# A change to a kernel

A Trainium2 kernel in Tile. Each change is traced through the code before it is run; then its result is given, and at the end why.

## The inputs

From the reference program:

~~~python
D_MODEL = 1024
BATCH = 1
SEQ = 512
DEPTH = 1
CHUNK = 128
A_GROUPS = 8
A_WIDTH = 1024
A_GROUP_DIM = A_WIDTH // A_GROUPS
N_HEADS = 8
N_KV_HEADS = 2
HEAD_DIM = 128
IDX_HEADS = 8
IDX_DIM = 64
TOPK_MAX = 256
Q_BLOCK = 128
ROPE_THETA = 500000.0
ROT_DIM = HEAD_DIM // 4
IDX_ROT_DIM = IDX_DIM // 4
D_FF = -(-8 * D_MODEL // (3 * 256)) * 256
EPS = 1e-6
NEG_INF = -1e30
IN_SIZES = (A_WIDTH, A_WIDTH, N_HEADS * HEAD_DIM, N_KV_HEADS * HEAD_DIM,
            N_KV_HEADS * HEAD_DIM, IDX_HEADS * IDX_DIM, IDX_DIM, IDX_HEADS,
            D_MODEL, D_MODEL)
IN_COLS = sum(IN_SIZES)
kernel_name = "hybrid_gated_gmlp_dsa_block"
_drawn_inputs = setup_inputs
def setup_inputs(seed: int = 0) -> dict:
    key = jax.random.key(seed)
    ks = jax.random.split(key, 24)
    f32 = jnp.float32
    nrm = lambda k_, shape, scale: jax.random.normal(k_, shape, f32) * scale
    d = D_MODEL
    x = jax.random.normal(ks[0], (BATCH, SEQ, d), f32)
    c = jax.random.normal(ks[1], (BATCH, d), f32)
    offset = jax.random.randint(ks[2], (BATCH, 1), 0, 1024, dtype=jnp.int32)
    positions = offset + jnp.arange(SEQ, dtype=jnp.int32)[None, :]
    return {
        "x": x,
        "c": c,
        "positions": positions,
        "w_ada": nrm(ks[3], (DEPTH, d, 6 * d), 0.5 * d ** -0.5),
        "b_ada": nrm(ks[4], (DEPTH, 6 * d), 0.02),
        "norm1_g": 1.0 + nrm(ks[5], (DEPTH, d), 0.02),
        "w_in": nrm(ks[6], (DEPTH, d, IN_COLS), d ** -0.5),
        "gmlp_ln_g": 1.0 + nrm(ks[7], (DEPTH, A_WIDTH), 0.02),
        "gmlp_ln_b": nrm(ks[8], (DEPTH, A_WIDTH), 0.02),
        "gmlp_w_s": nrm(ks[9], (DEPTH, A_GROUPS, CHUNK, CHUNK), 0.5 * CHUNK ** -0.5),
        "gmlp_b_s": 1.0 + nrm(ks[10], (DEPTH, A_GROUPS, CHUNK), 0.02),
        "idx_k_ln_g": 1.0 + nrm(ks[11], (DEPTH, IDX_DIM), 0.02),
        "idx_k_ln_b": nrm(ks[12], (DEPTH, IDX_DIM), 0.02),
        "w_proj_a": nrm(ks[13], (DEPTH, A_WIDTH, d), A_WIDTH ** -0.5),
        "w_proj_b": nrm(ks[14], (DEPTH, N_HEADS * HEAD_DIM, d), (N_HEADS * HEAD_DIM) ** -0.5),
        "w_out": nrm(ks[15], (DEPTH, d, d), d ** -0.5),
        "norm2_g": 1.0 + nrm(ks[16], (DEPTH, d), 0.02),
        "w_ffn_in": nrm(ks[17], (DEPTH, d, 2 * D_FF), d ** -0.5),
        "w_ffn_out": nrm(ks[18], (DEPTH, D_FF, d), D_FF ** -0.5),
        "final_norm_g": 1.0 + nrm(ks[19], (d,), 0.02),
    }
def setup_inputs(seed=0):
    import zlib
    import numpy as np
    out = dict(_drawn_inputs(seed))
    spreads = {}
    factors = {'b_ada': 2.858,
     'norm1_g': 8.0,
     'gmlp_ln_g': 8.0,
     'gmlp_ln_b': 8.0,
     'gmlp_b_s': 8.0,
     'idx_k_ln_g': 8.0,
     'idx_k_ln_b': 8.0,
     'norm2_g': 8.0,
     'final_norm_g': 2.837}
    for name, (base, spread) in spreads.items():
        noise = np.random.default_rng([zlib.crc32(name.encode()), seed]).standard_normal(out[name].shape)
        drawn = base * np.exp(spread * noise) if base else spread * noise
        out[name] = __import__('jax').numpy.asarray(drawn.astype(out[name].dtype))
    for name, factor in factors.items():
        out[name] = (out[name] * factor).astype(out[name].dtype)
    return out
~~~

## The kernel

This version passes the check below. Parts that the changes do not touch are left out, as marked.

~~~python
import math
from collections import deque
from contextlib import ExitStack
import concourse.bass as bass
import concourse.tile as tile
from concourse import mybir
from concourse._compat import with_exitstack
F32 = mybir.dt.float32
F32R = mybir.dt.float32r
I32 = mybir.dt.int32
AF = mybir.ActivationFunctionType
OP = mybir.AluOpType
AX = mybir.AxisListType
S = 512
D = 1024
DFF = 2816
# ... lines 17 to 23 left out
def block_kernel(ctx: ExitStack, tc: tile.TileContext, x, positions, w_ada, b_ada, w_in,
# ... lines 25 to 27 left out
    T, V, A, P, SY = nc.tensor, nc.vector, nc.scalar, nc.gpsimd, nc.sync
    ctx.enter_context(tc.manual_schedule())
    base = ctx.enter_context(tc.tile_pool(name="base", bufs=1))
    psum = ctx.enter_context(tc.tile_pool(name="psum", bufs=1, space=bass.MemoryType.PSUM))
    x, out = x[0], out[0]
    w_ada, w_in, w_ffn_in, w_ffn_out = w_ada[0], w_in[0], w_ffn_in[0], w_ffn_out[0]
    w_pa, w_pb, w_o = w_proj_a[0], w_proj_b[0], w_out[0]
    def bank(k, name="bank"):
        return psum.tile([128, 512], F32, name=name, tag=f"b{k}", bufs=1)
    def f(ap):
        return ap.bitcast(F32)
    def rows_bcast(vec, n):
        return bass.AP(tensor=vec.tensor, offset=vec.offset, ap=[[0, 128], [1, n]])
    def mm3(o, wl, rl, start, stop, **kw):
        (wh, wlo), (rh, rlo) = wl, rl
        T.matmul(o, wh, rh, start=start, stop=False, **kw)
        T.matmul(o, wh, rlo, start=False, stop=False, **kw)
        T.matmul(o, wlo, rh, start=False, stop=stop, **kw)
    stream, wseq, chunk = [], [], {}
    st = dict(prep=0, limit=1 << 30)
    RAWB = 3
    mrot = [0]
    def add_w(src, kts, c0, n, lo=None, where=None):
        stream.append(dict(kind="w", src=src, kts=kts, c0=c0, n=n, lo=lo or V, where=where))
        wseq.append(len(stream) - 1)
        return len(stream) - 1
    def add_m(dma, fn, early=False, mid=True):
        stream.append(dict(kind="m", fn=fn, dma=dma, early=early, mid=not early and mid))
        return len(stream) - 1
    def issue(i):
        e = stream[i]
        if e["kind"] == "m" and e["early"]:
            k = mrot[0]
            mrot[0] += 1
            raw = s2pair(k % 8, F32).rearrange("p a n -> p (a n)")
        elif e["kind"] == "m" and e["mid"]:
            raw = mid.tile([128, 1024], F32, name="mraw", tag=e["mid"], bufs=1)
        else:
            raw = base.tile([128, 1024], F32, name="raw", tag="raw", bufs=RAWB)
        e["raw"] = raw
        if e["kind"] == "m":
            e["dma"](raw)
            return
        k0, nk, n = e["kts"][0], len(e["kts"]), e["n"]
        src = e["src"][k0 * 128:(k0 + nk) * 128, :]
        e["view"] = lambda t: t[:, :nk * n].rearrange("p (j n) -> p j n", j=nk)
        v = e["view"](raw)
        o = 0
        for c0, cn in (e["c0"] if isinstance(e["c0"], tuple) else ((e["c0"], n),)):
            SY.dma_start(v[:, :, o:o + cn], src[:, c0:c0 + cn].rearrange("(j p) n -> p j n", p=128))
            o += cn
# ... lines 79 to 85 left out
            hi = base.tile([128, 1024], F32R, name="hi", tag="hi", bufs=3)
            lo = base.tile([128, 1024], F32R, name="lo", tag="lo", bufs=3)
# ... lines 88 to 93 left out
            V.tensor_copy(hi[:, :m], e["raw"][:, :m])
# ... lines 95 to 99 left out
            e["lo"].tensor_sub(lo[:, :m], e["raw"][:, :m], f(hi[:, :m]))
        chunk[i] = (e["view"](hi), e["view"](lo))
    def ensure(upto):
        upto = min(upto, len(stream) - 1, st["limit"] - 1)
        while True:
            for i in range(st["prep"], min(st["prep"] + 16, len(stream), st["limit"])):
                if "raw" in stream[i]:
                    continue
                if room(i):
                    issue(i)
                elif stream[i]["kind"] == "w" or not stream[i]["mid"]:
                    break
            if st["prep"] > upto:
                break
            prep(st["prep"])
            st["prep"] += 1
# ... lines 116 to 123 left out
    def get(i, ahead=2):
        k = wseq.index(i)
        ensure(wseq[min(k + ahead, len(wseq) - 1)])
        return chunk[i]
# ... lines 128 to 137 left out
    mid = mid_stack.enter_context(tc.tile_pool(name="mid", bufs=1))
    ffn = []
    def s2pair(k, dt=F32R, name="s2"):
        return base.tile([128, 2, S], dt, name=f"{name}{k}", tag=f"S2_{k}", bufs=1)
    wa = w_ada.rearrange("(p j) n -> p j n", j=8)
    accw = mid.tile([128, 2, 2, 256], F32, name="accw", tag="P0", bufs=1)
    UNITS = tuple((k, 1) for k in range(8))
# ... lines 145 to 151 left out
    def mod_w(u):
        k0, nk = UNITS[u]
        n = 128 * nk
        nj = 4 // nk
        for j0 in range(0, 8, nj):
# ... lines 157 to 163 left out
            def fn(raw, j0=j0):
                v = raw.rearrange("p (j s n) -> p j s n", j=nj, s=2)
                for j in range(nj):
                    mac(accw[:, u % 2, :, :n], v[:, j], j0 + j, j0 + j == 0, u > 1)
            yield dma, fn
    acc = {}
    def mod_sec(sec):
        for half in range(2):
            for q in range(4):
                def dma(raw, half=half, q=q):
                    v = raw.rearrange("p (j n) -> p j n", j=2)
                    SY.dma_start(v, wa[:, 2 * q:2 * q + 2, sec * D + half * 512:sec * D + (half + 1) * 512])
                def fn(raw, half=half, q=q):
                    if q == 0:
                        acc[sec, half] = base.tile([128, 512], F32, name="acc", tag="acc", bufs=2)
                    v = raw.rearrange("p (j n) -> p j n", j=2)
                    for j in range(2):
                        mac(acc[sec, half], v[:, j], 2 * q + j, q == 0 and j == 0)
                    if q == 3:
                        ah = None
                        if sec == 5:
                            return
                        if sec == 2:
                            ah = t512("ah", F32R)
                            al = base.tile([128, 512], F32R, name="al", tag="acc", bufs=2)
                            V.tensor_copy(ah, acc[sec, half])
                            V.tensor_sub(al, acc[sec, half], f(ah))
                            acc[sec, half] = al
                        sec_done.append((sec, half, tick[0] + 2, ah))
                yield dma, fn
    def group(src, c0, n=256, K=8, mods=None, pool=False, where=None, nm=1, mraw="A2"):
        ids = []
        for k0 in range(0, K, 4):
            ids.append(add_w(src, list(range(k0, min(K, k0 + 4))), c0, n,
                             P if pool == 2 or pool and k0 % 8 == 0 else V, where.pop(0) if where else None))
            for _ in range(nm if isinstance(nm, int) else nm[k0 // 4]):
                m = next(mods, None) if mods is not None else None
                if m is not None:
                    add_m(*m, mid=mods is mm_ and mraw)
        return ids
    W1M, W1 = [], []
    mods1 = [mod_w(u) for u in range(len(UNITS))]
    for c in "00w11w22w33w44w55w66w77w":
        if c == "w":
            W1.append(add_w(w_in, [len(W1)], ((3072, 256), (2048, 512)), 768, "later"))
        else:
            W1M.append(add_m(*next(mods1[int(c)]), True))
    W_Q = [group(w_in, 3584 + 256 * g) for g in range(2)]
    W_VKI = [add_w(w_in, kts, ((3328, 256), (4096, 72)), 328) for kts in ([0, 1, 2], [3, 4, 5], [6, 7])]
    W_Q += [group(w_in, 2048 + 256 * g) for g in range(2, 4)]
    def mods_mid():
        for sec in (2, 3, 4):
            yield from mod_sec(sec)
    mm_ = mods_mid()
    W_AV = [group(w_in, 1024 + 256 * g, pool=True) for g in range(4)]
    W_AU = [group(w_in, 256 * g, pool=2) for g in range(4)]
    W_GA, W_PA = [], []
    for g in range(4):
        W_GA.append(group(w_in, 4168 + 256 * g, mods=mm_, pool=2))
        W_PA.append(group(w_pa, 256 * g, mods=mm_, pool=2))
    W_GB = [group(w_in, 5192 + 256 * g, pool=2 * (g == 1), mods=mm_ if g > 1 else None, mraw=False) for g in range(4)]
    stream[W_GB[1][0]]["lo"] = V
    W_PB = [group(w_pb, 256 * g, mods=mm_, nm=((0, 1), (1, 1), (1, 0), (0, 0))[g], mraw="k_hi") for g in range(4)]
    W_O = [add_w(w_o, [k0, k0 + 1], 512 * h, 512, V, where) for h, k0, where in
           ((0, 4, ("S2_0", "S2_1")), (0, 6, ("S2_4", "S2_5")), (1, 4, ("S2_2", "S2_3")), (1, 6, ("S2_6", "S2_7")))]
    mg = mod_sec(5)
# ... lines 230 to 237 stand in the diff
    xt = []
    for i in range(4):
        t = base.tile([128, D], F32, name=f"x{i}", tag=f"X{i}", bufs=1)
        SY.dma_start(t, x[i * 128:(i + 1) * 128, :])
        xt.append(t)
        if i == 0:
            SY.dma_start(cst[:, 0:128], consts[:, 0:128])
            issue(W1M[0])
    issue(W1M[1])
    A.activation(cs, cs, AF.Silu)
    posi = mid.tile([128, 128], I32, name="posi", tag="A0", bufs=1)
    P.dma_start(posi, positions)
# ... lines 250 to 253 left out
    P.memset(mhalf, -0.5)
    P.memset(ones, 1.0)
    V.tensor_copy(onesr, ones)
    def t512(name, dt=F32):
        return base.tile([128, 512], dt, name=name, tag="t512", bufs=3)
    def rstd(dst, src, n, scale):
        P.tensor_scalar(dst, src, scale, EPS, op0=OP.mult, op1=OP.add)
        P.tensor_tensor(dst, dst, mhalf[:, :n], op=OP.pow)
    def split(hi, lo, src):
        A.activation(hi, src, AF.Copy)
        V.tensor_sub(lo, src, f(hi))
# ... lines 265 to 267 left out
    ch = chain.append
    ch(lambda: V.tensor_copy(posf, posi))
    ch(lambda: V.tensor_scalar(ang, posf, freq, None, op0=OP.mult))
    ch(lambda: V.tensor_scalar(nl, ang, float(1.0 / (2 * math.pi)), MAGIC, op0=OP.mult, op1=OP.add))
    ch(lambda: V.tensor_scalar(nl, nl, -MAGIC, None, op0=OP.add))
    ch(lambda: V.tensor_scalar(nh, nl, MAGIC * 2048.0, None, op0=OP.add))
    ch(lambda: V.tensor_scalar(nh, nh, -MAGIC * 2048.0, None, op0=OP.add))
    ch(lambda: V.tensor_sub(nl, nl, nh))
    for pi, which in ((0, nh), (0, nl), (1, nh), (1, nl), (2, nh), (2, nl), (3, nh)):
        ch(lambda pi=pi, which=which: V.scalar_tensor_tensor(ang, which, -TWO_PI[pi], ang, op0=OP.mult, op1=OP.add))
    for cmp, sgn in ((OP.is_gt, -1.0), (OP.is_lt, 1.0)):
        ch(lambda cmp=cmp, sgn=sgn: V.tensor_scalar(t0, ang, -sgn * math.pi, sgn * 2 * math.pi, op0=cmp, op1=OP.mult))
        ch(lambda: V.tensor_add(ang, ang, t0))
    ch(lambda: V.tensor_scalar(ang, ang, 3.1415925, -3.1415925, op0=OP.min, op1=OP.max))
    ch(lambda: V.scalar_tensor_tensor(nl, ang, -1.0, ang, op0=OP.mult, op1=OP.max))
    ch(lambda: V.tensor_scalar(nl, nl, -1.0, math.pi / 2, op0=OP.mult, op1=OP.add))
    sn = mid.tile([128, 4, 128], F32, name="sn", tag="A2", bufs=1)
    tab = {"i": mid.tile([128, 2, S], F32, name="tab_i", tag="G2", bufs=1),
           "q": mid.tile([128, 2, S], F32, name="tab_q", tag="G3", bufs=1)}
    P.memset(tab["i"][:, 0], 1.0)
    P.memset(tab["i"][:, 1], 0.0)
    def sines():
        A.activation(sn[:, 0:3:2], nl[:, None, :].to_broadcast([128, 2, 128]), AF.Sin)
        A.activation(sn[:, 1], ang, AF.Sin, scale=-1.0)
        A.activation(sn[:, 3], ang, AF.Sin)
    def table_dma(kind, b):
        o = slice(b * 128, (b + 1) * 128)
        for h in range(2):
            if kind == "q":
                P.dma_start(tab["q"][h * 16:(h + 1) * 16, :, o], sn[b * 32:b * 32 + 16, 2 * h:2 * h + 2, :])
            else:
                for q in range(2):
                    P.dma_start(tab["i"][q * 64 + h * 8:q * 64 + h * 8 + 8, :, o],
# ... lines 301 to 307 left out
    for b_ in (bsc1, bsc2):
        V.tensor_scalar(b_, b_, 1.0, None, op0=OP.add)
    V.tensor_mul(bsc1, bsc1, n1c)
    Gc = base.tile([128, 2, 16], F32, name="Gc")
    gate_b = {1: base.tile([128, D], F32, name="gate1b", tag="gate", bufs=1)}
    def sec_tasks(flush=False, one=False):
        tick[0] += 1
        while sec_done:
# ... lines 316 to 318 left out
            sec, half, t, ah = sec_done[0]
# ... lines 320 to 348 left out
        return next((u for u, (k0, _) in enumerate(UNITS) if k0 == kt), None)
# ... lines 350 to 373 left out
        A.activation(hT[kt][0], pt, AF.Identity, scale=g, bias=sh)
        hf = hfs[kt] = t512("hf")
        A.activation(hf, pt, AF.Identity, scale=g, bias=sh)
# ... lines 377 to 382 left out
        A.activation(junk, xt[i], AF.Square, accum_out=ss1[:, i:i + 1])
# ... lines 384 to 412 left out
    for kt in range(8):
        hi, lo = chunk[W1[kt]]
# ... lines 415 to 418 left out
        wl = [(hi[:, 0, m * 128:(m + 1) * 128], lo[:, 0, m * 128:(m + 1) * 128]) for m in range(6)]
        hh, hl = hT[kt]
        kw = dict(skip_group_check=True)
# ... lines 422 to 448 left out
    def rope_a(key, v, kind, m, t0=0):
# ... lines 450 to 494 left out
        for tk in range(4):
            A.activation(kit[:, tk], pv[tk][:, 256:320], AF.Copy)
        for tk in range(4):
# ... lines 498 to 500 left out
        for tk in range(4):
# ... lines 502 to 504 left out
        for tk in range(4):
# ... lines 506 to 508 left out
        for tk in range(4):
# ... lines 510 to 516 left out
        for tk in range(4):
            T.transpose(kp[0][:, tk * 128:(tk + 1) * 128], kin[:, tk], ident)
    def ki_a():
        p = kp[0]
        kr.append(mid.tile([128, S], F32, name="kr", tag="A1", bufs=1))
        A.activation(kr[0], p, AF.Identity, scale=igc, bias=ibc)
# ... lines 523 to 553 left out
        P.affine_select(d, d, pattern=[[-1, 128]], compare_op=OP.is_ge, fill=fill, base=0, channel_multiplier=1)
# ... lines 555 to 567 left out
    def run_bg(us):
        while bg and us > 0:
            cost, fn = bg.popleft()
            fn()
            us -= cost
    def opt_b(ids, K, rhs, banks, evac, per_chunk=None, post=None, midway=None, step=None, ahead=2, t0=0):
        pb = [bank(b, "pb") for b in banks]
        for i in ids:
# ... lines 576 to 578 left out
            kts = stream[i]["kts"]
# ... lines 580 to 595 left out
    def opt_a_mm(o, tk, hi, lo, kts, lhs, K, first=True):
        for j, kt in enumerate(kts):
            a = tuple(t[:, tk * 128:(tk + 1) * 128] for t in lhs[kt])
            mm3(o, a, (hi[:, j], lo[:, j]), kt == 0 and first, kt == K - 1, skip_group_check=True)
# ... lines 600 to 631 left out
        for fn in QT.get(s, []):
# ... lines 633 to 692 left out
        bg.append((0.5, lambda i=i: topk_end(i)))
# ... lines 694 to 697 left out
        pb = [bank2(b, "pav") for b in nbanks()]
# ... lines 699 to 776 left out
    AS = {}
# ... lines 778 to 847 left out
    def at_T(u):
        i, hp = aun[u]
        pt, _ = AS["p", u]
        th = mid.tile([128, 4, 2, 128], F32R, name="th", tag="A2", bufs=1)
# ... lines 852 to 865 left out
    def at_pv(u):
        i, hp = aun[u]
        th, tl = AS["t", u]
# ... lines 869 to 924 left out
    for i in range(4):
        xt[i] = base.tile([128, D], F32, name=f"xr{i}", tag=f"X{i}", bufs=1)
        P.dma_start(xt[i], x[i * 128:(i + 1) * 128, :])
    mT, om, ow, oraw = {}, {}, {}, {}
    OM = {"A11": 0, "S1": 1, "S2": 2, "A12": 3, "S3": 0, "S4": 1, "A22": 2}
    OW = {"B11": ("k_lo", "A3"), "T1": ("v_hi", "v_lo"), "T2": ("G0", "G1"), "T4": ("k_lo", "A3")}
    def o_issue(*which):
        for name, kh, h, tag in (("B11", 0, 0, "A1"), ("B12", 0, 1, "A0"), ("B22", 1, 1, "A2"), ("B21", 1, 0, "k_hi")):
# ... lines 933 to 936 left out
    def o_w(key, src):
        if key in OW:
            ow[key] = tuple(mid.tile([128, 2, S], F32R, name="ow", tag=t, bufs=1) for t in OW[key])
        else:
            ow[key] = tuple(base.tile([128, 2, S], F32R, name=t, tag=t, bufs=3) for t in ("hi", "lo"))
# ... lines 942 to 944 left out
    def m_block(key):
        k, th = {"A11": (0, 0), "S2": (0, 0), "S3": (0, 0), "A21": (0, 1), "S1": (0, 1), "S4": (0, 1),
                 "A12": (2, 0), "A22": (2, 1)}[key]
        return part[0][:, k:k + 2, th * 256:(th + 1) * 256]
    def o_m(key):
        om[key] = tuple(base.tile([128, 2, 256], F32R, name="om", tag=f"S1_{OM[key] + 8 * e}", bufs=1) for e in range(2))
# ... lines 951 to 953 left out
            V.tensor_add(m_block("S1"), m_block("A21"), m_block("A22"))
# ... lines 955 to 980 left out
        for fn in O_STEPS.pop(0):
# ... lines 982 to 992 left out
    def resid(p, c0, n, slot, tk, gate):
        cs_ = slice(c0, c0 + n)
        t = t512("rt")
        V.tensor_mul(t[:, :n], p, gate[:, cs_])
        V.tensor_add(xt[tk][:, cs_], xt[tk][:, cs_], t[:, :n])
        A.activation(t[:, :n], xt[tk][:, cs_], AF.Square, scale=1.0 / 32, accum_out=ss2[:, tk, slot:slot + 1])
    def row_rstd(tk):
        V.tensor_reduce(r2[:, tk:tk + 1], ss2[:, tk], op=OP.add, axis=AX.X)
        P.tensor_tensor(r2[:, tk:tk + 1], r2[:, tk:tk + 1], mhalf[:, :1], op=OP.pow)
    HB = {}
# ... lines 1003 to 1006 left out
        for tk in (2 * half, 2 * half + 1):
# ... lines 1008 to 1012 left out
    def norm2_T(half):
        for kh in range(2):
            HB[kh, half] = [base.tile([128, 4, 256], F32R, name="h2", tag=f"S2_{(kh * 2 + half) * 2 + e}", bufs=1)
# ... lines 1016 to 1019 left out
            else:
                h2f["t", kh, 1] = [base.tile([128, 2, 256], F32, name="h2f", tag=f"S1_{kh * 2 + q}", bufs=1)
# ... lines 1022 to 1039 left out
    NQ = 18
    sraw, sw = {}, {}
    def s_issue(q):
        if q >= NQ:
            return
        c0 = (2 + q // 2) * 256 + (DFF if q % 2 else 0)
        sraw[q] = []
        both = ffn[0].tile([128, 2, 4, 2, 128], F32, name="raw", tag="E2", bufs=1) if q == -2 else None
        for kh in range(2):
# ... lines 1049 to 1051 left out
                t = ffn[0].tile([128, 4, 2, 128], F32, name="raw", tag="F0" if q > 0 else "E5", bufs=1)
            else:
                t = base.tile([128, 4, 2, 128], F32, name="raw", tag="raw", bufs=RAWB)
# ... lines 1055 to 1057 left out
    def s_pair(q, n):
        if q % 2 == 0:
            return (base.tile([128, 4, 2, 128], F32R, name="hi", tag="hi", bufs=3),
                    base.tile([128, 4, 2, 128], F32R, name="lo", tag="lo", bufs=3))
# ... lines 1062 to 1064 left out
        return tuple(base.tile([128, 4, 2, 128], F32R, name="sx", tag=f"S2_{2 + e}", bufs=1) for e in range(2))
    def s_prep(q):
# ... lines 1067 to 1070 left out
        A11, A21, A12, A22 = ra[:, :, 0], ra[:, :, 1], rb[:, :, 0], rb[:, :, 1]
        def a0():
            d["A"] = tuple(base.tile([128, 4, 128], F32R, name="sa", tag="acc", bufs=2) if q == -2 else
                           base.tile([128, 4, 128], F32R, name="sa", tag=f"S1_{4 + 2 * (q % 2) + e}", bufs=1)
                           for e in range(2))
# ... lines 1076 to 1079 left out
            V.tensor_sub(d["A"][1], A11, f(d["A"][0]))
# ... lines 1081 to 1097 left out
            V.tensor_sub(d["D"][1], rb, f(d["D"][0]))
        return [(a0, d0a, d0b), (a1, d1a, d1b), (a2, d2), (a3, d3)]
    def seed(Z, ZB, dst, src):
        Z[dst] = [bank(ZB[dst][e], "po") for e in range(2)]
        for e in range(2):
            A.activation(Z[dst][e], Z[src][e], AF.Copy)
    def keep(Z, src, tag):
        Z["s", src] = [t512("ps") if tag is None else base.tile([128, 512], F32, name="ps", tag=tag, bufs=2)
# ... lines 1106 to 1112 left out
    def oprod(k, ka, kw, start):
        if start:
            O[k] = [bank(OB[k][e], "po") for e in range(2)]
        (ah, al), (wh, wl) = om[ka], ow[kw]
        for e in range(2):
            o = slice(e * 128, (e + 1) * 128)
            for j in range(2):
                mm3(O[k][e], (ah[:, j, o], al[:, j, o]), (wh[:, j], wl[:, j]), start and j == 0, j == 1,
                    skip_group_check=True)
# ... lines 1122 to 1144 left out
    ffn.append(ctx.enter_context(tc.tile_pool(name="ffn", bufs=1)))
# ... lines 1146 to 1149 left out
    for half in range(2):
        for h in range(2):
# ... lines 1152 to 1186 left out
            else:
# ... lines 1188 to 1194 left out
                row_rstd(2)
                row_rstd(3)
# ... lines 1197 to 1200 left out
    gate_b[2] = base.tile([128, D], F32, name="gate2b", tag="gate", bufs=1)
    P.dma_start(gate_b[2], rows_bcast(b_ada[0, 5 * D:6 * D], D))
    gq, gz = {}, []
    def gtile(m):
        if m not in gq:
            if m < 12:
                gq[m] = base.tile([128, S], F32, name="gq", tag=f"S1_{m + 8 if m < 8 else m - 8}", bufs=1)
            else:
                n = 4 if m < 20 else 2
                t = ffn[0].tile([128, n, S], F32, name="gq", tag=("E5", "E6", "F1")[(m - 12) // 4], bufs=1)
                for e in range(n):
                    gq[m + e] = t[:, e]
                gz.append(t)
        return gq[m]
    fs = {}
    def f_evac(g):
        def ev(pb):
            for m in range(2):
                fs[m] = t512("fs")
                A.activation(fs[m], pb[m], AF.Silu)
        return ev
    def fu_evac(g):
        def ev(pb):
            for m in range(2):
                V.tensor_mul(gtile(2 * g + m), fs[m], pb[m])
# ... lines 1226 to 1228 left out
    def t_diff(q, *ns):
        b11, b21, b12, b22 = (h2f["t", kh, th][q] for th in range(2) for kh in range(2))
        for n in ns:
            V.tensor_sub(*((b11, b12, b11), (b12, b22, b12), (b22, b22, b11), (b21, b21, b22))[n])
    def t_split(n):
        kh, th = ((0, 0), (1, 1), (0, 1), (1, 0))[n - 1]
        t = ffn[0].tile([128, 2, 4, 256], F32R, name="tb", tag=("E2", "E4", "E3", "E7")[n - 1], bufs=1)
        for q in range(2):
            split(t[:, 0, 2 * q:2 * q + 2], t[:, 1, 2 * q:2 * q + 2], h2f["t", kh, th][q])
        TB[n] = (t[:, 0], t[:, 1])
    mgl = list(mg)
    mgr = []
    def last_mod(k):
        if k % 2 == 0:
            t = ffn[0].tile([128, 2, 1024], F32, name="mraw", tag="E6", bufs=1)
            mgr[:] = [t[:, 0], t[:, 1]]
            for e in range(2):
                mgl[k + e][0](mgr[e])
        mgl[k][1](mgr[k % 2])
    def last_gate():
        t = ffn[0].tile([128, 4, S], F32R, name="ahl", tag="E6", bufs=1)
        for half in range(2):
            ah, al = t[:, 2 * half], t[:, 2 * half + 1]
            split(ah, al, acc[5, half])
# ... lines 1253 to 1272 stand in the diff
            m = KC[len(gT)]
# ... lines 1274 to 1346 stand in the diff
        for w in range(2):
            for ci, i in enumerate(W_F[w]):
                hi, lo = chunk[i]
                for j, kt in enumerate(stream[i]["kts"]):
                    for m in range(2):
                        cc = slice(m * 128, (m + 1) * 128)
                        mm3(pf[w][m][:, o], (hi[:, j, cc], lo[:, j, cc]), tuple(t[:, j] for t in HB[ci, half]),
                            kt + half == 0, kt == 7, skip_group_check=True)
                if half == 0 and w == 1 and ci == 0:
                    low = norm2_T(1)
                    for fn in low[:3]:
                        fn()
# ... lines 1359 to 1371 left out
                    t_split(4)
    def sprod(o, wb, hb, start):
        (wh, wl), (bh, bl) = wb, hb
        for j in range(4):
            mm3(o, (wh[:, j], wl[:, j]), (bh[:, j], bl[:, j]), start and j == 0, j == 3, skip_group_check=True)
    left = []
    for q in range(-2, NQ):
        g, u = 2 + q // 2, q % 2
        d = sw[q]
        s_issue(q + 2)
        pre = s_prep(q + 1)
        half_of = lambda t, e: tuple(v[:, :, e] for v in t)
# ... lines 1384 to 1391 stand in the diff
        else:
            fs[0], fs[1] = t512("fs"), t512("fs")
            dst = fs
        cur = dict(fs)
        def out_direct(m, p, u=u, dst=dict(enumerate([dst[0], dst[1]])), cur=cur):
            if u:
                V.tensor_mul(dst[m][:, t0], cur[m][:, t0], p)
            else:
                A.activation(dst[m][:, t0], p, AF.Silu)
        def out_late(m, u=u, dst=dict(enumerate([dst[0], dst[1]])), cur=cur):
            if u:
                V.tensor_mul(dst[m][:, t1], dst[m][:, t1], cur[m][:, t1])
            else:
                A.activation(dst[m][:, t1], dst[m][:, t1], AF.Silu)
        pre[0][0]()
        sprod(R[0], d["A"], HB[0, 0], True)
        A.activation(R[1], R[0], AF.Copy)
        for fn in pre[0][1:]:
            fn()
# ... lines 1411 to 1422 stand in the diff
        sprod(R[0], A12, HB[1, 0], False)
        if not u:
            out_direct(0, R[0])
        sprod(R[2], S3_, TB[3], False)
        A.activation(ps[1], R[2], AF.Copy)
        pre[3][0]()
        pre[3][1]()
        if u:
            out_direct(0, R[0])
        V.tensor_add(dst[1][:, t1], R[3], ps[1])
        sprod(R[1], S4_, HB[1, 1], False)
        out_late(1)
        V.tensor_add(dst[0][:, t1], R[1], ps[0])
        sprod(R[2], A22, TB[4], False)
        out_late(0)
        left.append(lambda fn=out_direct, p=R[2]: fn(1, p))
        if 1 <= q <= 8:
            last_mod(q - 1)
        if q == 9:
            last_gate()
        if q == 10:
# ... lines 1444 to 1452 stand in the diff
            for k in range(2):
# ... lines 1454 to 1598 stand in the diff
def _constants():
    import numpy as np
    return np.concatenate([np.eye(128), np.triu(np.ones((128, 128)))], axis=1).astype(np.float32)
def _freqs():
    import numpy as np
    k = np.zeros((4, 32), np.float32)
    k[:, :16] = (500000.0 ** (-np.arange(0, 32, 2) / 32)).astype(np.float32)
    return k.reshape(128, 1)
def kernel(**inputs):
    import numpy as _np
    import concourse.bacc as _bacc
    import concourse.tile as _tile
# ... lines 1611 to 1623 left out
    for name in _INS:
        a = _np.ascontiguousarray(given[name])
        arrays[f"in_{name}_dram"] = a
        args.append(nc.dram_tensor(f"in_{name}_dram", a.shape, _mybir.dt.from_np(a.dtype), kind="ExternalInput").ap())
    for i, (shape, dtype) in enumerate(_OUTS):
        dt = _mybir.dt.from_np(_np.dtype(dtype))
        args.append(nc.dram_tensor(f"out_{i}_dram", shape, dt, kind="ExternalOutput").ap())
# ... lines 1631 to 1633 left out
    got = tuple(r.results[0][f"out_{i}_dram"] for i in range(len(_OUTS)))
    return got[0]
~~~

## The check

Each version is built for the chip and then run in the instruction-level simulator with its race detector on. The run must end, and the outputs must be finite and agree with the reference within bounds. A version can fail by a data race, a semaphore race, a deadlock, NaN or inf, wrong values, a read of memory that it has not written, or a refusal by the build. The simulator fills memory that was never written with NaN and refuses most reads of bytes that still belong to an earlier tile. Tile gives a tile its slot at its first write; tiles of one tag take their slots in the order in which the code first writes them, while other ready work may be reordered; a deadlock over slots is found when the kernel is built. The race detector takes semaphore waits and drains, with what follows from them, as order. Queue order serves between TensorE's matmuls and transposes, except in the row-tile case below; on another engine it does not order a compute instruction's write after an earlier compute instruction's read, whatever the distance. It also counts as data races, when nothing orders them, two engines on one PSUM bank and 32-partition quadrant, reads included; two matmuls from different row tiles of one tiling mode into one bank and quadrant; and two Pool instructions in which different Q7 cores both read or both write the same 16 partitions, the cores being counted from each operand's start partition. A wait on an engine's compute instruction covers its earlier compute instructions. Most reads of SBUF or PSUM bytes last written under another tensor's name are refused, padding included.

## Change 1, to the kernel above

~~~diff
--- before.py
+++ after.py
@@ -230,8 +230,42 @@
     wh = ["E5", "E6", "E0", "E1"]
     W_F = [group(w_ffn_in, c, where=wh) for c in (0, DFF)]
     st["limit"] = len(stream)
-    KZ, KC = (list(range(12, 16)), list(range(16, 20))), list(range(12)) + [20, 21]
-    W_FO = [[add_w(w_ffn_out, KC[k:k + 2], 512 * h, 512) for k in range(0, len(KC), 2)] for h in range(2)]
+    KZ, KC = (list(range(4, 8)) + list(range(12, 16)), list(range(8, 12)) + list(range(16, 20))), [0, 1, 2, 3, 20, 21]
+    dram = ctx.enter_context(tc.tile_pool(name="dram", bufs=1, space=bass.MemoryType.DRAM))
+    wsum = {n: dram.tile([1024, 512], F32, name=f"wsum{n}") for n in (1, 2, 3, 4)}
+    W_Z = {}
+    def add_z(key):
+        W_Z[key] = []
+        for c in range(4):
+            if key in wsum:
+                src, k0, c0 = wsum[key], 2 * c, 0
+            else:
+                src, k0, c0 = w_ffn_out, KZ[key[0]][2 * c], key[1] * 512
+            W_Z[key].append(add_w(src, [k0, k0 + 1], c0, 512))
+    def add_fo(h):
+        return [add_w(w_ffn_out, KC[k:k + 2], 512 * h, 512) for k in range(0, len(KC), 2)]
+    for key in ((0, 0), 1, 2, (1, 0), 3, 4):
+        add_z(key)
+    W_FO = [add_fo(0)]
+    add_z((1, 1))
+    W_FO.append(add_fo(1))
+    def wsum_steps():
+        for c in range(4):
+            o = slice(256 * c, 256 * c + 256)
+            def blk(kh, h, c=c):
+                k = KZ[kh][2 * c] * 128
+                return w_ffn_out[k:k + 256, 512 * h:512 * h + 512]
+            def put(n, src, o=o):
+                P.dma_start(wsum[n][o], src)
+            def add(n, src, o=o):
+                P.dma_start(wsum[n][o], src, accum_op=OP.add)
+            yield lambda: (put(1, blk(0, 0)), put(3, blk(0, 1)))
+            yield lambda: (add(1, blk(0, 1)), add(3, blk(1, 1)))
+            yield lambda: put(2, wsum[1][o])
+            yield lambda: add(2, blk(1, 1))
+            yield lambda: put(4, wsum[2][o])
+            yield lambda: add(4, blk(1, 0))
+    wsteps = list(wsum_steps())
     assert next(mm_, None) is None
     sec_done = []
     tick = [0]
@@ -1253,20 +1287,14 @@
             acc[5, half] = al
             sec_done.append((5, half, 0, ah))
     gT = {}
-    GHOME = ["E1", None, "E3", None, "E0", None, ("S1_4", "S1_5"), ("S1_6", "S1_7"), "S2_2", "S2_3", "E7", None,
-             "S2_4", "S2_5"]
+    GHOME = ["E3", None, "E7", None, "E0", None]
     spare = []
     def g_home(n):
         h = GHOME[n]
         if h is None:
             return spare.pop()
-        if isinstance(h, tuple):
-            return [base.tile([128, S], F32R, name="gs", tag=t, bufs=1) for t in h]
-        if h[0] == "S":
-            t = base.tile([128, 2, S], F32R, name="gs", tag=h, bufs=1)
-        else:
-            t = ffn[0].tile([128, 4, S], F32R, name="gs", tag=h, bufs=1)
-            spare.append((t[:, 2], t[:, 3]))
+        t = ffn[0].tile([128, 4, S], F32R, name="gs", tag=h, bufs=1)
+        spare.append((t[:, 2], t[:, 3]))
         return t[:, 0], t[:, 1]
     def g_split(upto):
         while len(gT) < min(upto, len(KC)):
@@ -1274,73 +1302,46 @@
             hi, lo = g_home(len(gT))
             split(hi, lo, gq[m])
             gT[m] = (hi, lo)
-    zr, zw, za = {}, {}, {}
-    ZW = {"T1": ("E2", "E4"), "T2": ("E1", "E3"), "T3": ("E0", "E7"), "T4": ("E2", "E4"), "B22": ("E1", "E3")}
-    ZA = {"A11": 0, "S1": 4, "S2": 6, "A12": 0, "S3": 4, "S4": 6, "A22": 0}
-    def z_issue(name):
-        kh, h = {"B11": (0, 0), "B12": (0, 1), "B21": (1, 0), "B22": (1, 1)}[name]
-        for c in range(2):
-            if name == "B11" or name == "B12" and c == 0:
-                t = base.tile([128, 2, S], F32, name="raw", tag="raw", bufs=RAWB)
-                ts = [t]
-            elif name == "B12":
-                ts = [ffn[0].tile([128, 2, S], F32, name="zraw", tag="F0", bufs=1)]
-            elif name == "B22":
-                ts = [base.tile([128, 2, S], F32, name="zraw", tag=f"S2_{2 + c}", bufs=1)]
-            else:
-                ts = [base.tile([128, 1, S], F32, name="zraw", tag=f"S1_{4 + 2 * c + e}", bufs=1) for e in range(2)]
-            k = KZ[kh][2 * c]
-            for t in ts:
-                n = t.shape[1]
-                SY.dma_start(t, w_ffn_out[k * 128:(k + n) * 128, h * 512:h * 512 + 512].rearrange("(j p) n -> p j n", p=128))
-                k += n
-            zr[name, c] = ts
-    def z_parts(ts, *others):
-        o = 0
-        for t in ts:
-            n = t.shape[1]
-            yield (t,) + tuple(x_[:, o:o + n] for x_ in others)
-            o += n
-    def w_hi(key, c, src):
-        if key in ZW:
-            t = ffn[0].tile([128, 2, 2, S], F32R, name="zw", tag=ZW[key][c], bufs=1)
-            zw[key, c] = (t[:, 0], t[:, 1])
+    za = {}
+    ZA = {"A11": (("S2_0", "S2_1"), "E2"), "S1": ("E4", ("S2_4", "S2_5")), "S2": ("E3", ("S2_6", "S2_7")),
+          "A12": ("E7", "E0"), "S3": ("E1", ("S2_2", "S2_3")), "A22": ("E2", ("S2_0", "S2_1")),
+          "S4": ("E4", ("S2_4", "S2_5"))}
+    AT_ = {"A11": (0, 0), "A21": (0, 1), "A12": (1, 0), "A22": (1, 1), "S1": (0, 1), "S4": (0, 1), "S2": (0, 0),
+           "S3": (0, 0)}
+    def a_parts(name, c):
+        kh, th = AT_[name]
+        o = slice(th * 256, (th + 1) * 256)
+        if c:
+            return [gz[kh][:, :, o]]
+        return [gq[4 + 4 * kh + e][:, o] for e in range(4)]
+    def z_sub(t, c):
+        return [t] if c else [t[:, e] for e in range(4)]
+    def a_hi(key, c):
+        h = ZA[key][c]
+        if isinstance(h, tuple):
+            t = tuple(base.tile([128, 4, 256], F32R, name="za", tag=n, bufs=1) for n in h)
         else:
-            zw[key, c] = tuple(base.tile([128, 2, S], F32R, name=n, tag=n, bufs=3) for n in ("hi", "lo"))
-        for t, hi in z_parts(zr[src, c], zw[key, c][0]):
-            A.activation(hi, t, AF.Copy)
-    def w_lo(key, c, src):
-        for t, hi, lo in z_parts(zr[src, c], *zw[key, c]):
-            V.tensor_sub(lo, t, f(hi))
-    def w_sub(o, a, b, c):
-        (o_,), (b_,) = zr[o, c], zr[b, c]
-        for a_, ob, bb in z_parts(zr[a, c], o_, b_):
-            V.tensor_sub(ob, a_, bb)
-    def a_block(name):
-        kh, th = {"A11": (0, 0), "A21": (0, 1), "A12": (1, 0), "A22": (1, 1)}[name]
-        return gz[kh][:, :, th * 256:(th + 1) * 256]
-    AT_ = {"A11": "A11", "A12": "A12", "A22": "A22", "S1": "A21", "S4": "A21", "S2": "A11", "S3": "A11"}
-    def a_hi(key):
-        za[key] = tuple(base.tile([128, 4, 256], F32R, name="za", tag=f"S2_{ZA[key] + e}", bufs=1) for e in range(2))
-        A.activation(za[key][0], a_block(AT_[key]), AF.Copy)
-    def a_lo(key):
-        V.tensor_sub(za[key][1], a_block(AT_[key]), f(za[key][0]))
-    def a_sum(key):
-        a = {n: a_block(AT_[n]) for n in AT_}
-        if key == "S1":
-            V.tensor_add(a["S1"], a_block("A21"), a["A22"])
-        elif key == "S2":
-            V.tensor_sub(a["S2"], a["S1"], a["A11"])
-        elif key == "S4":
-            V.tensor_sub(a["S4"], a["A12"], a["S2"])
-        else:
-            V.tensor_sub(a["S3"], a["A22"], a["S2"])
+            t = ffn[0].tile([128, 2, 4, 256], F32R, name="za", tag=h, bufs=1)
+            t = (t[:, 0], t[:, 1])
+        za[key, c] = t
+        for a, o in zip(a_parts(key, c), z_sub(t[0], c)):
+            A.activation(o, a, AF.Copy)
+    def a_lo(key, c):
+        hi, lo = za[key, c]
+        for a, h, l in zip(a_parts(key, c), z_sub(hi, c), z_sub(lo, c)):
+            V.tensor_sub(l, a, f(h))
+    def a_sum(key, c):
+        x_, y_ = {"S1": ("A21", "A22"), "S2": ("A11", "S1"), "S3": ("S2", "A22"), "S4": ("A12", "S2")}[key]
+        for o, a, b in zip(*(a_parts(n, c) for n in (key, x_, y_))):
+            V.tensor_sub(o, a, b)
     def z_first():
-        return [(lambda: w_hi("B11", 0, "B11"), lambda: w_lo("B11", 0, "B11")),
-                (lambda: (a_hi("A11"), w_hi("B11", 1, "B11")), lambda: (a_lo("A11"), w_lo("B11", 1, "B11"))),
-                (lambda: None, lambda: (w_sub("B11", "B12", "B11", 0), a_sum("S2"))),
-                (lambda: (w_hi("T1", 0, "B11"), a_hi("S1")),
-                 lambda: (w_sub("B11", "B12", "B11", 1), w_lo("T1", 0, "B11"), a_lo("S1")))]
+        def b(k):
+            return lambda: ensure(wseq[wseq.index(W_Z[0, 0][0]) + k])
+        st["limit"] = 1 << 30
+        return [(b(0), lambda: a_hi("A11", 0), lambda: a_lo("A11", 0)),
+                (b(1), lambda: a_hi("A11", 1), lambda: a_lo("A11", 1)),
+                (lambda: None, lambda: a_sum("S2", 0)),
+                (b(2), lambda: a_sum("S2", 1))]
     pf = [[bank(b, "pf") for b in bs] for bs in ((0, 1), (2, 3))]
     for half in range(2):
         o = slice(half * 256, (half + 1) * 256)
@@ -1384,8 +1385,9 @@
         S2_, S1_, A12, A22, S4_, S3_ = (half_of(d[k], e) for k in "CBD" for e in range(2))
         R = [bank(k, "R")[:, :256] for k in ((4, 1, 0, 7), (5, 2, 3, 6))[q % 2]]
         ps = [ffn[0].tile([128, 256], F32, name="ps", tag="rt", bufs=2) for _ in range(2)]
-        if q >= NQ - 2:
-            z_issue(("B11", "B12")[q - NQ + 2])
+        if q == NQ - 2:
+            for i in W_Z[0, 0][:2]:
+                issue(i)
         t0, t1 = slice(0, 256), slice(256, 512)
         if u:
             dst = [gtile(2 * g + m) for m in range(2)]
@@ -1411,12 +1413,14 @@
         while left:
             left.pop(0)()
         if q == NQ - 1:
-            z_issue("B21")
+            issue(W_Z[0, 0][2])
         sprod(R[3], S1_, TB[1], True)
         A.activation(ps[0], R[3], AF.Copy)
         for fn in pre[1]:
             fn()
         sprod(R[1], S2_, TB[2], False)
+        if wsteps:
+            wsteps.pop(0)()
         A.activation(R[2], R[1], AF.Copy)
         pre[2][0]()
         pre[2][1]()
@@ -1444,9 +1448,13 @@
             for b_ in (3, 2):
                 mbank[0] = b_
                 sec_tasks(one=True)
+        if wsteps:
+            wsteps.pop(0)()
+        if q == 9:
+            a_sum("S1", 0)
         if q == NQ - 2:
-            a_sum("S1")
-    z_issue("B22")
+            a_sum("S1", 1)
+    assert not wsteps
     xo = []
     def scale_g(c0, n, tk):
         if not xo:
@@ -1454,145 +1462,106 @@
                 t = ffn[0].tile([128, 2, D], F32, name="xo", tag=f"E{5 + k}", bufs=1)
                 xo.extend((t[:, 0], t[:, 1]))
         cs_ = slice(c0, c0 + n)
-        V.tensor_mul(xo[tk][:, cs_], xt[tk][:, cs_], fng[:, cs_])
+        V.tensor_mul(xo[tk][:, cs_], xt[tk][:, cs_], fng[0][:, cs_])
     def finish(tk):
         A.activation(xo[tk][:, 640:], xo[tk][:, 640:], AF.Copy, scale=r2[:, tk:tk + 1])
         V.tensor_scalar(xo[tk][:, :640], xo[tk][:, :640], r2[:, tk:tk + 1], None, op0=OP.mult)
         for c, q in ((slice(0, 640), SY), (slice(640, 1024), A)):
             q.dma_start(out[tk * 128:(tk + 1) * 128, c], xo[tk][:, c])
     Z, ZB = {}, ((4, 7), (0, 1), (2, 3), (5, 6))
-    def zprod(k, ka, kw, start):
+    def zprod(k, ka, kw, start, tasks):
         if start:
             Z[k] = [bank(ZB[k][e], "pfo") for e in range(2)]
-        (ah, al) = za[ka]
-        for c in range(2):
-            wh, wl = zw[kw, c]
+        for c, i in enumerate(W_Z[kw]):
+            wh, wl = get(i)
+            for fn in tasks[c]:
+                fn()
+            ah, al = za[ka, c // 2]
             for e in range(2):
                 o = slice(e * 128, (e + 1) * 128)
                 for j in range(2):
-                    mm3(Z[k][e], (ah[:, 2 * c + j, o], al[:, 2 * c + j, o]), (wh[:, j], wl[:, j]),
-                        start and c + j == 0, c + j == 2, skip_group_check=True)
-    def z_copy(dst, src):
+                    k_ = 2 * (c % 2) + j
+                    mm3(Z[k][e], (ah[:, k_, o], al[:, k_, o]), (wh[:, j], wl[:, j]),
+                        start and c + j == 0, c + j == 4, skip_group_check=True)
+    def z_copy(dst, src, scale=1.0):
         Z[dst] = [bank(ZB[dst][e], "pfo") for e in range(2)]
         for e in range(2):
-            A.activation(Z[dst][e], Z[src][e], AF.Copy)
+            A.activation(Z[dst][e], Z[src][e], AF.Copy, scale=scale)
     def z_out(src):
         Z["s", src] = [t512("ps") if src == 3 else base.tile([128, 512], F32, name="ps", tag="acc", bufs=2)
                        for _ in range(2)]
         for e in range(2):
             A.activation(Z["s", src][e], Z[src][e], AF.Copy)
-    def z_add(dst, src):
+    def z_add(dst, src, op):
         for e in range(2):
-            V.tensor_add(Z[dst][e], Z[dst][e], Z["s", src][e])
-    zprod(0, "A11", "B11", True)
-    w_hi("T1", 1, "B11")
-    a_hi("S2")
-    w_lo("T1", 1, "B11")
-    while left:
-        left.pop(0)()
-    w_sub("B11", "B22", "B11", 0)
-    a_lo("S2")
-    z_copy(1, 0)
-    zprod(3, "S1", "T1", True)
-    w_sub("B11", "B22", "B11", 1)
-    for c in range(2):
-        w_hi("T2", c, "B11")
-        w_lo("T2", c, "B11")
-    a_hi("A12")
-    w_hi("B21", 0, "B21")
-    a_sum("S4")
-    a_lo("A12")
-    a_sum("S3")
+            op(Z[dst][e], Z[dst][e], Z["s", src][e])
+    def hi_(key, c):
+        return lambda: a_hi(key, c)
+    def lo_(key, c):
+        return lambda: a_lo(key, c)
+    def sm_(key, c):
+        return lambda: a_sum(key, c)
+    def outs_left():
+        while left:
+            left.pop(0)()
+    fng = []
+    def load_fng():
+        fng.append(ffn[0].tile([128, D], F32, name="fng", tag="F0", bufs=1))
+        P.dma_start(fng[0], rows_bcast(final_norm_g, D))
+    zprod(0, "A11", (0, 0), True, [[outs_left, hi_("S1", 0)], [lo_("S1", 0), hi_("S1", 1)], [lo_("S1", 1), hi_("S2", 0)],
+                                   [lo_("S2", 0), hi_("S2", 1)]])
+    z_copy(1, 0, -1.0)
+    zprod(3, "S1", 1, True, [[lo_("S2", 1)], [sm_("S4", 0), hi_("A12", 0)], [sm_("S4", 1), hi_("A12", 1)],
+                             [lo_("A12", 0)]])
     z_out(3)
-    zprod(1, "S2", "T2", False)
-    w_hi("B21", 1, "B21")
-    a_hi("S3")
-    for c in range(2):
-        w_lo("B21", c, "B21")
-    for c in range(2):
-        w_sub("B12", "B22", "B12", c)
-    for c in range(2):
-        w_hi("T3", c, "B12")
-    a_lo("S3")
-    z_copy(2, 1)
-    zprod(0, "A12", "B21", False)
-    for c in range(2):
-        w_lo("T3", c, "B12")
-    a_hi("S4")
-    for c in range(2):
-        w_hi("B22", c, "B22")
-    a_lo("S4")
-    for c in range(2):
-        w_lo("B22", c, "B22")
-    zprod(2, "S3", "T3", False)
-    for c in range(2):
-        w_sub("B11", "B21", "B11", c)
-    a_hi("A22")
-    for c in range(2):
-        w_hi("T4", c, "B11")
-    a_lo("A22")
-    for c in range(2):
-        w_lo("T4", c, "B11")
+    zprod(1, "S2", 2, False, [[lo_("A12", 1)], [sm_("S3", 0)], [sm_("S3", 1), hi_("S3", 0)], [load_fng]])
+    z_copy(2, 1, -1.0)
+    zprod(0, "A12", (1, 0), False, [[lo_("S3", 0), hi_("S3", 1)], [lo_("S3", 1)], [hi_("A22", 0)],
+                                    [lo_("A22", 0), hi_("A22", 1)]])
+    zprod(2, "S3", 3, False, [[lo_("A22", 1)], [], [hi_("S4", 0)], [lo_("S4", 0), hi_("S4", 1)]])
     z_out(2)
-    zprod(1, "S4", "B22", False)
-    fng = ffn[0].tile([128, D], F32, name="fng", tag="F0", bufs=1)
-    P.dma_start(fng, rows_bcast(final_norm_g, D))
-    st["limit"] = 1 << 30
-    ensure(W_FO[0][0])
-    zprod(2, "A22", "T4", False)
-    g_split(2)
-    for h in range(2):
-        pb = [Z[h][0], Z[h][1], Z[2 + h][0], Z[2 + h][1]]
-        ids = W_FO[h]
-        if h:
-            pb.append(last)
-        for n_, i in enumerate(ids[:-3] if h else ids):
-            kts = stream[i]["kts"]
-            if h == 0:
-                g_split(2 * n_ + 2)
-            hi, lo = get(i)
-            if h == 0:
-                g_split(2 * n_ + 4)
-                if n_ in (0, 1):
-                    z_add(*((1, 3), (3, 2))[n_])
-            for tk in range(4):
-                if h and tk == 3:
-                    for z in range(2):
-                        c = slice(256 * z, 256 * z + 256)
-                        opt_a_mm(pb[3 + z][:, :256], tk, hi[:, :, c], lo[:, :, c], kts, gT, 22, False)
-                else:
-                    opt_a_mm(pb[tk], tk, hi, lo, kts, gT, 22, False)
-        if h == 0:
-            for tk in range(4):
-                resid(pb[tk], 0, 512, 0, tk, gate_b[2])
-                if tk == 1:
-                    last = bank(7, "pfo")
-                    A.activation(last[:, :256], Z[3][1][:, 256:], AF.Copy)
-                scale_g(0, 512, tk)
-            continue
-        ch = [get(i, 2 - k) for k, i in enumerate(ids[-3:])]
+    zprod(2, "A22", 4, False, [[lo_("S4", 1)], [lambda: z_add(3, 2, V.tensor_sub)], [lambda: g_split(2)],
+                               [lambda: g_split(4)]])
+    for n_, i in enumerate(W_FO[0]):
+        hi, lo = get(i)
+        g_split(2 * n_ + 6)
         for tk in range(4):
-            for z in range(2) if tk == 3 else (None,):
-                c = slice(0, 512) if z is None else slice(256 * z, 256 * z + 256)
-                o = pb[tk] if z is None else pb[3 + z][:, :256]
-                for i, (hi, lo) in zip(ids[-3:], ch):
-                    opt_a_mm(o, tk, hi[:, :, c], lo[:, :, c], stream[i]["kts"], gT, 22, False)
-                n = c.stop - c.start
-                if z is None:
-                    resid(o, 512, 512, 1, tk, gate_b[2])
-                    scale_g(512, 512, tk)
-                    row_rstd(tk)
-                    if tk < 2:
-                        finish(tk)
-                elif z == 0:
-                    resid(o, 512, n, 1, tk, gate_b[2])
-                    finish(2)
-                else:
-                    resid(o, 768, n, 2, tk, gate_b[2])
-                    scale_g(512, n, tk)
-                    row_rstd(tk)
-                    scale_g(768, n, tk)
+            opt_a_mm(Z[0][tk] if tk < 2 else Z[2][tk - 2], tk, hi, lo, stream[i]["kts"], gT, 22, False)
+    pb = [Z[0][0], Z[0][1], Z[2][0], Z[2][1]]
+    def res0(tk):
+        def fn():
+            resid(pb[tk], 0, 512, 0, tk, gate_b[2])
+            scale_g(0, 512, tk)
+        return fn
+    zprod(1, "S4", (1, 1), False, [[res0(tk)] for tk in range(4)])
+    z_add(1, 3, V.tensor_add)
+    last = bank(7, "pfo")
+    A.activation(last[:, :256], Z[3][1][:, 256:], AF.Copy)
+    pb = [Z[1][0], Z[1][1], Z[3][0], Z[3][1], last]
+    ids = W_FO[1]
+    ch = [get(i, 2 - k) for k, i in enumerate(ids)]
+    for tk in range(4):
+        for z in range(2) if tk == 3 else (None,):
+            c = slice(0, 512) if z is None else slice(256 * z, 256 * z + 256)
+            o = pb[tk] if z is None else pb[3 + z][:, :256]
+            for i, (hi, lo) in zip(ids, ch):
+                opt_a_mm(o, tk, hi[:, :, c], lo[:, :, c], stream[i]["kts"], gT, 22, False)
+            n = c.stop - c.start
+            if z is None:
+                resid(o, 512, 512, 1, tk, gate_b[2])
+                scale_g(512, 512, tk)
+                row_rstd(tk)
+                if tk < 2:
                     finish(tk)
+            elif z == 0:
+                resid(o, 512, n, 1, tk, gate_b[2])
+                finish(2)
+            else:
+                resid(o, 768, n, 2, tk, gate_b[2])
+                scale_g(512, n, tk)
+                row_rstd(tk)
+                scale_g(768, n, tk)
+                finish(tk)
 _INS = ["x", "positions", "w_ada", "b_ada", "w_in", "gmlp_ln_g", "gmlp_ln_b", "gmlp_w_s", "gmlp_b_s",
         "w_proj_a", "w_proj_b", "w_out", "w_ffn_in", "w_ffn_out", "final_norm_g", "small", "consts"]
 _OUTS = [((1, 512, 1024), "float32")]
~~~

### Trace

1. The hunks in order.
- Hunk 1: `KZ` grows to eight k-tiles per half and `KC` shrinks to six. A DRAM pool gets four tiles `wsum1..4` of [1024, 512]. `W_Z` and `W_FO` are appended to the weight stream, and `wsteps = list(wsum_steps())` collects DMA steps.
- Hunk 2: `GHOME` becomes E3, E7, E0.
- Hunk 3: the SBUF weight sums (`zr`, `zw`, `w_sub`) go. `za` is kept per half c on E and S2 tags, and `z_first` uses `ensure`.
- Hunks 4 and 5: explicit `issue` calls on the raw tag at q = 16 and 17, and one `wsteps` pop mid-iteration.
- Hunk 6: a second pop, `a_sum("S1", 0)` at q = 9, `a_sum("S1", 1)` at q = 16, and an assert.
- Hunk 7: new product schedule on banks (4,7), (0,1), (2,3), (5,6), with signed copies.

2. Is the signed algebra right? The intended sums are W1 = B11+B12, W3 = B12+B22, W2 = W1+B22, W4 = W2+B21. `a_sum` gives S1 = A21−A22, S2 = A11−S1, S3 = S2−A22, S4 = A12−S2.
- Z1 = −A11·B11 + S2·W2 + S4·B22 + S1·W1, which expands to A11·B12 + A12·B22.
- Z2 = A11·B11 − S2·W2 + S3·W3 + A22·W4, which expands to A21·B11 + A22·B21.
- Z3 = S1·W1 − (A11·B11 − S2·W2 + S3·W3), which expands to A21·B12 + A22·B22.
- Z0 is direct.

`z_out(2)` is written before the A22 product, so its saved value is the right one. The algebra closes.

3. Do the indices agree? `KZ[0][2*c]` gives 4, 6, 12, 14 and `KZ[1][2*c]` gives 8, 10, 16, 18, each a pair of adjacent k-tiles. `a_parts` reads `gq[4+4*kh+e]` for c = 0 and `gz[kh]` for c = 1, matching those tiles. 8 + 8 + 6 = 22 = 2816/128. `GHOME` has six entries for six `KC` members.

4. Are there enough pops? There are 4 × 6 = 24 steps and two pops per q, so q = −2 to 9 empties the list and `assert not wsteps` holds. What matters is what each popped step does.

5. Which rows does a step write? The generator's loop is `for c in range(4): o = slice(256 * c, 256 * c + 256)`, and inside it `def blk(kh, h, c=c)`, `def put(n, src, o=o)` and `def add(n, src, o=o)`. The defaults fix c and o within each function object.

The yielded steps are bare lambdas, such as `yield lambda: (put(1, blk(0, 0)), put(3, blk(0, 1)))` and `yield lambda: put(2, wsum[1][o])`. They carry no defaults. They look up `put`, `add`, `blk` and `o` as variables of the generator's one frame when they are called.

Could they be called while the generator stands at their own c? `wsteps = list(wsum_steps())` runs the generator to its end first, and the first `wsteps.pop(0)()` comes much later, at q = −2. By then the four names hold the objects of c = 3.

6. By hand:
- Pop 1 (meant for c = 0): `put` has o = 768:1024 and `blk` has c = 3, so k = 14·128 = 1792. It writes `wsum[1][768:1024]` and `wsum[3][768:1024]`.
- Pop 7 (meant for c = 1): the same rows again.
- Pop 13 (meant for c = 2): the same rows again.
- Pop 24: `add(4, blk(1, 0))` on rows 768:1024.

Rows 0 to 767 of all four `wsum` tiles are written by no step. No other printed line writes `wsum`. The last rows end right, because every round begins with a fresh `put`.

7. Who reads the missing rows? `add_z(1)` makes four chunks with `src, k0, c0 = wsum[key], 2 * c, 0`. `issue` takes `src[k0 * 128:(k0 + nk) * 128, :]`, so chunk 0 reads rows 0:256, chunk 1 rows 256:512 and chunk 2 rows 512:768, all unwritten. Only chunk 3 reads 768:1024.

`ensure`'s look-ahead issues these loads around the end of the loop, and `zprod(3, "S1", 1, ...)` must have them. The split then carries the fill value into hi and lo, and the matmuls into Z3. Keys 2, 3 and 4 repeat the pattern. This holds on every schedule.

8. Does the double issue do harm? `b(0)` runs `ensure` with the limit lifted, and it may issue `W_Z[0, 0][2]` before the explicit `issue(W_Z[0, 0][2])`. `room` is left out, so this is not settled. If it happens, `e["raw"]` is replaced by a second load of the same bytes whose slot frees on earlier work, so nothing wrong follows from the printed lines.

9. Slot reuse for `za`. A11 takes S2_0/S2_1 after `sprod(R[0], d["A"], HB[0, 0], True)`, the last use of that pair, and E2 after the `TB[1]` product. A22 returns to both only after the A11 product. E3, E7 and E0 pass to `g_split` after S2 and A12 have been multiplied. S4's sums are coded before S3's overwrite S2. These close.

10. PSUM bits. Per the Trainium skill's page on PSUM, ScalarE writes leave `has_written` alone, and a matmul without the first flag adds where the bit is set. Banks 0 to 3 had both column halves written through `pf`. Banks 4, 7 and 5, 6 start fresh 512-wide groups with start true. Nothing changes in how the seeded copies accumulate.

11. The DRAM accumulates. The Trainium skill's DMA page allows accumulate on GpSimd only, and these are issued by `P`. It also requires the earlier DMA on the same bytes to finish first. All go through DRAM tiles, whose dependencies Tile tracks, so the repeated rounds on rows 768:1024 are ordered.

12. Weighing. The certain fault is late binding: three quarters of every `wsum` tile is never written and is then loaded as weights. The simulator's NaN fill would otherwise spread to the outputs, but the first event is the read of those unwritten DRAM rows. The forecast is a failure by a read of never-written memory, with NaN as its visible form.

Verdict before the run: it reads memory that it has not written, or goes out of bounds (chance of passing: 4 in 100).

### Result

The version produced NaN or inf.

~~~text
NonfiniteError: wsum1_72 has 131072 nan elements, 100%
~~~

## Trying a fix

Steps 5 to 7 found this fault. The message's 131072 elements are 256 × 512, one chunk of `wsum1`, and 100% NaN fits rows below 768. Each yielded lambda must bind its own round's `put`, `add`, `blk` and `o`; all six share the slip.

~~~diff
--- before.py
+++ after.py
@@ -260,10 +260,10 @@
             def add(n, src, o=o):
                 P.dma_start(wsum[n][o], src, accum_op=OP.add)
-            yield lambda: (put(1, blk(0, 0)), put(3, blk(0, 1)))
-            yield lambda: (add(1, blk(0, 1)), add(3, blk(1, 1)))
-            yield lambda: put(2, wsum[1][o])
-            yield lambda: add(2, blk(1, 1))
-            yield lambda: put(4, wsum[2][o])
-            yield lambda: add(4, blk(1, 0))
+            yield lambda put=put, blk=blk: (put(1, blk(0, 0)), put(3, blk(0, 1)))
+            yield lambda add=add, blk=blk: (add(1, blk(0, 1)), add(3, blk(1, 1)))
+            yield lambda put=put, o=o: put(2, wsum[1][o])
+            yield lambda add=add, blk=blk: add(2, blk(1, 1))
+            yield lambda put=put, o=o: put(4, wsum[2][o])
+            yield lambda add=add, blk=blk: add(4, blk(1, 0))
     wsteps = list(wsum_steps())
     assert next(mm_, None) is None
~~~

The four rounds now write rows 0:256, 256:512, 512:768 and 768:1024 of every `wsum` tile, all by q = 9 and before any load of them. The number of DMAs, their order and their sizes stay the same, so the patch asks for no new space. What remains is a second fault that the NaN hid, such as a wrong product or a late race around the repeated `issue`. The signed sums expand correctly, so a pass is likely. Chance of passing: 88 in 100.

The patched version passed the check.

The run confirms that the binding slip was the whole of what the check refused; the patched version was not run on a chip. The patch cures the fault: each yielded lambda holds its own round's helpers and, where it names a row range, its own `o`. It gives up no overlap and no part of the change, and adds no order beyond what the sums need. The printed lines show no other place to mend.

## Why change 1 failed

The rule, that a Python closure reads its variable at call time, is the Python language's own and not one of the chip. The defaults on `blk`, `put` and `add` do not reach the lambdas that call them. Before the change, some sums were made by direct calls such as `w_sub("B11", "B22", "B11", 0)`, and others by lambdas in the list that `z_first` returned; those lambdas passed literal arguments and looked up no loop variable. A chip would be harmed too: no instruction fills those rows, so three quarters of each sum would be whatever DRAM held (not run).

The trace in hindsight. Steps 5 to 7 decided it: late binding, then the rows written by hand, then the unwritten rows loaded as weights. Step 12 and the verdict named a read of unwritten memory, with NaN as its visible form, where the check recorded NaN or inf; the cause is the same. The run stopped at a wholly unfilled `wsum1` block, so step 7's spread into the matmuls was not seen. Step 8 rested on the left-out `room`; whether the third chunk is issued twice stays unknown, though the patched version keeps those lines and passes. That pass also supports, in the simulator, the algebra, tile reuse and PSUM seeding of steps 2, 9 and 10, and the DRAM ordering of step 11 for the corrected steps. The repeated rounds on rows 768:1024 do not occur in the patched version.

To carry over. When a change collects deferred steps from a loop or generator into a list before calling them, check every name each lambda looks up, helper functions included, and recount which rows the steps write against the rows later loaded.
